# A change to a kernel

A Trainium2 kernel in raw Bass. Each change is traced through the code before it is run; then its result is given, and at the end why.

## The inputs

From the reference program:

~~~python
D_MODEL = 1024
BATCH = 1
SEQ = 256
DEPTH = 2
N_A_LAYERS = DEPTH // 2
N_B_LAYERS = DEPTH - N_A_LAYERS
MIX_W = D_MODEL
MEM_LEN = 256
MEM_HEADS = 4
MEM_HEAD_DIM = 64
MEM_W = MEM_HEADS * MEM_HEAD_DIM
SEQ_MIX_W = MIX_W - MEM_W
HGRN_EXPAND = 128
HGRN_HEADS = SEQ_MIX_W // HGRN_EXPAND
HGRN_DK = HGRN_EXPAND
HGRN_DV = SEQ_MIX_W // HGRN_HEADS
HGRN_CHUNK = 64
SB_HEAD_DIM = 64
SB_HEADS = SEQ_MIX_W // SB_HEAD_DIM
SB_BLOCK = 128
A_IN_W = 4 * SEQ_MIX_W + MEM_W
B_IN_W = SEQ_MIX_W + MEM_W
N_GROUPS = 4
EXPERTS_PER_GROUP = 4
N_EXPERTS = N_GROUPS * EXPERTS_PER_GROUP
TOP_K_IN_GROUP = 2
D_EXPERT = 256
DEEPNORM_ALPHA = (2 * DEPTH) ** 0.25
DEEPNORM_BETA = (8 * DEPTH) ** -0.25
LN_EPS = 1e-5
RMS_EPS = 1e-6
DEPTH_2 = 1
N_MIXERS = 2
N_ATTN_LAYERS = (DEPTH_2 + N_MIXERS - 1) // N_MIXERS
N_SSM_LAYERS = DEPTH_2 // N_MIXERS
ATTN_HEAD_DIM = 64
ATTN_HEADS = D_MODEL // ATTN_HEAD_DIM
Q_BLOCK = 128
SSM_EXPAND = 2
SSM_D_INNER = SSM_EXPAND * D_MODEL
SSM_HEAD_DIM = 64
def setup_inputs(seed=0):
    out = dict(first_inputs(seed))
    for name, value in second_inputs(seed + 1).items():
        if name != "x":
            out[name + "_2"] = value
    return out
def setup_inputs(seed=0):
    import zlib
    import numpy as np
    out = dict(_drawn_inputs(seed))
    spreads = {}
    factors = {'mem': 3.185,
     'a_gnorm': 8.0,
     'w_mem_kv': 3.141,
     'b_group': 8.0,
     'b_router': 8.0,
     'ln_mix_b_2': 2.844,
     'ffn_conv_b_2': 8.0,
     'ln_ffn_b_2': 2.956,
     'ple_b_gate_2': 24.108}
    for name, (base, spread) in spreads.items():
        noise = np.random.default_rng([zlib.crc32(name.encode()), seed]).standard_normal(out[name].shape)
        drawn = base * np.exp(spread * noise) if base else spread * noise
        out[name] = __import__('jax').numpy.asarray(drawn.astype(out[name].dtype))
    for name, factor in factors.items():
        out[name] = (out[name] * factor).astype(out[name].dtype)
    return out
~~~

## The kernel

This version passes the check below. Parts that the changes do not touch are left out, as marked.

~~~python
import math
from contextlib import ExitStack
import concourse.bass as bass
from concourse import mybir
F32 = mybir.dt.float32
F32R = mybir.dt.float32r
I32 = mybir.dt.int32
I8 = mybir.dt.int8
ALU = mybir.AluOpType
ACT = mybir.ActivationFunctionType
AX = mybir.AxisListType.X
P = 128
D = 1024
T = 256
TB = T // P
KC = D // P
SEQ_W = 768
MEM_W = 256
# ... lines 19 to 34 left out
HALF = 2048
RING = 4
# ... lines 37 to 43 left out
AT = {}
_at = 0
for _name, _k in _sizes:
    AT[_name] = _at
# ... lines 48 to 51 left out
G_AT = {0: 0, 1: 2, 2: 4, 3: 7}
# ... lines 53 to 58 stand in the diff
_order = []
# ... lines 60 to 88 left out
def drained_by(name, who):
    upto = _order[:_order.index(name) + 1]
# ... lines 91 to 93 left out
    last = {}
# ... lines 95 to 100 left out
        self.eng, self.sem, self.n, self.dyn = eng, sem, 0, None
# ... lines 102 to 108 left out
    def link(self, ins):
        self.did(ins)
        self.settle()
    def enter(self, i, per):
        self.dyn, self.at, self.per = i * per, self.n, per
# ... lines 114 to 116 left out
def build(nc, a, out, FAST_LIMIT=0):
    ctx = ExitStack()
    with ctx:
# ... lines 120 to 122 left out
        def sem(name):
            if name not in sems:
                sems[name] = ctx.enter_context(nc.semaphore(name))
            return sems[name]
        raw = sb("raw", [P, RING, HALF])
        w_hi = sb("w_hi", [P, RING, HALF], F32R)
        w_lo = sb("w_lo", [P, RING, HALF], F32R)
        x_res = sb("x_res", [P, TB, D])
        xt_hi = sb("xt_hi", [P, KC, T], F32R)
        xt_lo = sb("xt_lo", [P, KC, T], F32R)
        mixed = sb("mixed", [P, TB, D])
        gain = sb("gain", [P, 2, D])
# ... lines 135 to 140 left out
        mem_k = sb("mem_k", [P, 2, 2, T])
        mem_v = sb("mem_v", [P, 2, TB, MEM_W])
# ... lines 143 to 147 left out
        before = sb("before", [P, P])
        upto = sb("upto", [P, P])
# ... lines 150 to 168 left out
        rstd = sb("rstd", [P, 16])
# ... lines 170 to 175 left out
        psum = ctx.enter_context(nc.psum_tensor("psum", [P, 8, 512], F32))
        def ar(at, *dims):
            n = 1
            for d in dims:
                n *= d
            v = arena[:, at:at + n]
            if len(dims) == 2:
                v = v.rearrange("p (a b) -> p a b", a=dims[0])
# ... lines 184 to 193 stand in the diff
        consts = sem("consts")
        consts_r = sem("consts_r")
        hi_split = sem("hi_split")
        lo_split = sem("lo_split")
        half_used = sem("half_used")
        drained_a, drained_v = sem("drained_a"), sem("drained_v")
        tr_done, tr_hi, tr_lo = sem("tr_done"), sem("tr_hi"), sem("tr_lo")
        small_h, small_l = sem("small_h"), sem("small_l")
        ln_done = sem("ln_done")
        var_ready, rstd_ready = sem("var_ready"), sem("rstd_ready")
        def w_half(h, part):
            return part[:, h % RING, :]
        block = ctx.enter_context(nc.Block())
        @block.sync
        def _(sp):
# ... lines 209 to 233 left out
            def experts(layer):
# ... lines 235 to 239 left out
                with sp.Fori(0, GROUPS) as g:
                    for n, (kind, j, half) in enumerate(GROUP_ORDER):
                        sp.wait_ge(lo_split, g * PER_G + (h + n - RING + 1))
# ... lines 243 to 250 left out
                            send(slot, [(v[:, i, :], wd[g, j, :, i, :]) for i in range(2)])
# ... lines 252 to 271 stand in the diff
            for j in range(3):
# ... lines 273 to 280 left out
            for layer in range(2):
# ... lines 282 to 293 left out
                else:
# ... lines 295 to 298 left out
                    sp.wait_ge(sem("mixed_ready"), 4)
# ... lines 300 to 305 stand in the diff
                    put(tm(wc, 2 * D + 512 * j, half))
# ... lines 307 to 309 left out
            for half in range(2):
# ... lines 311 to 319 stand in the diff
            for j in range(FC // 2):
# ... lines 321 to 325 left out
            for j in range(2):
                for half in range(2):
# ... lines 328 to 338 stand in the diff
            pool.memset(zeros_r[:].bitcast(F32), 0.0).then_inc(sem("zeros_set"), 1)
# ... lines 340 to 417 left out
        pl_s = ar(0, 4, 512)
# ... lines 419 to 460 left out
        def h_bank(j, dense):
            if dense:
# ... lines 463 to 465 left out
            return psum[:, 6 + c, :].rearrange("p (k t) -> p k t", t=P)
# ... lines 467 to 473 stand in the diff
        @block.tensor
        def _(pe):
            def mm(o, l, r, start, stop, skip=False):
                return pe.matmul(o, l, r, start=start, stop=stop, skip_group_check=skip)
# ... lines 478 to 482 left out
            def passes(hi, lo, whi, wlo):
                return ((hi, whi), (hi, wlo), (lo, whi))
            def nothing(share):
                pass
            def fm_half(name, xh, xl, s=None, after=nothing):
                h, _, banks, _ = UNITS[name]
                free(name)
                if h:
                    pe.wait_ge(lo_split, h + 1)
# ... lines 492 to 510 stand in the diff
                    tm256_block(name, b, xh, xl, after)
            def tm256_block(name, b, xh, xl, after=nothing, ks=range(KC)):
                h, _, banks, _ = UNITS[name]
                pe.wait_ge(lo_split, h + 1)
                wh, wl = (w_half(h, w).rearrange("p (k n) -> p k n", k=8) for w in (w_hi, w_lo))
                for k in ks:
                    ts = slice(P * b, P * b + P)
# ... lines 518 to 520 left out
                    if (b, k) == (1, KC - 1):
                        last.then_inc(half_used, 1)
                    after((KC * b + k + 1) / (2 * KC))
            def tm_half(h, half, banks, xh, xl, after=nothing):
                pe.wait_ge(lo_split, h + 1)
                wh, wl = (w_half(h, w).rearrange("p (k n) -> p k n", k=4) for w in (w_hi, w_lo))
                for b in range(TB):
                    for kk in range(4):
                        k = 4 * half + kk
                        ts = slice(P * b, P * b + P)
# ... lines 531 to 535 left out
            def tm_block(h, half, b, bank, xh, xl):
                pe.wait_ge(lo_split, h + 1)
                wh, wl = (w_half(h, w).rearrange("p (k n) -> p k n", k=4) for w in (w_hi, w_lo))
                ts = slice(P * b, P * b + P)
                for kk in range(4):
                    k = 4 * half + kk
                    for i, (x, w) in enumerate(passes(xh[:, k, ts], xl[:, k, ts], wh[:, kk, :], wl[:, kk, :])):
                        last = mm(psum[:, bank, :], x, w, k == 0 and i == 0, k == KC - 1 and i == 2, skip=True)
                if b:
                    last.then_inc(half_used, 1)
                return last
            def turn(s, src, chunk0, n=4):
                if s >= 2:
                    pe.wait_ge(tr_lo, s - 1)
                bank = 4 + 2 * (s % 2)
                for c in range(n):
                    for b in range(TB):
                        k = chunk0 + c
                        last = pe.transpose(psum[:, bank + c // 2, T * (c % 2) + P * b:T * (c % 2) + P * b + P],
                                            src[:, b, P * k:P * k + P], ident[:])
# ... lines 556 to 563 stand in the diff
            def keep_busy(n, bank):
                for _ in range(n):
                    mm(psum[:, bank, :], zeros_r[:], zeros_r[:].rearrange("p (o n) -> p o n", o=1)
                       .to_broadcast([P, 4, P]), True, True)
            def split_ready(s):
                pe.wait_ge(tr_lo, s + 1)
# ... lines 570 to 655 left out
            for p in range(3):
                for hh in range(2):
                    h = 2 * p + hh
                    cs = slice(P * h, P * h + P)
# ... lines 660 to 686 left out
            def project_chunks(layer, ks, b, js=(0, 1)):
                taken, chunks = (sem("b_taken"), B_CHUNK) if layer == 1 else (sem("fox_taken"), list(range(KC)))
                order = O_ROWS[layer][0] + O_ROWS[layer][1]
                for j in js:
                    for k in ks:
                        half = 0 if k in O_ROWS[layer][0] else 1
                        kk = O_ROWS[layer][half].index(k)
                        h = AT[f"O{layer}"] + 2 * half + j
                        pe.wait_ge(lo_split, h + 1)
                        pe.wait_ge(taken, chunks.index(k) + 1)
                        wh, wl = (w_half(h, w).rearrange("p (k n) -> p k n", k=4)[:, kk, :] for w in (w_hi, w_lo))
                        ts = slice(P * b, P * b + P)
# ... lines 699 to 701 left out
                        if b and kk == 3:
                            last.then_inc(half_used, 1)
                return last
            def finish_projection(layer):
                project_chunks(layer, O_ROWS[layer][1][3:], 0).then_inc(sem("o_done"), 1)
                for j in range(2):
# ... lines 708 to 714 stand in the diff
                    if k % 4 == 0:
                        split_ready(s + 2 * b + k // 4)
                    for i, x in enumerate((xt_hi, xt_lo)):
# ... lines 718 to 721 left out
            def logits_back(n, both, bank):
# ... lines 723 to 727 left out
                last.then_inc(sem("logits"), 1)
            def start_sums(c):
                for b in range(TB):
                    for i, x in enumerate((mt_hi, mt_lo)):
                        at = D * b + 512 * c
                        mm(psum[:, 2 * b + c, :], ident_r[:], x[:].rearrange("p k t -> p (k t)")[:, at:at + 512],
                           i == 0, False, skip=True)
            def experts(layer):
# ... lines 736 to 766 left out
                def gather(i):
                    pe.wait_ge(s["perm_ready"], i + 1)
                    for q in range(2):
                        for b in range(TB):
# ... lines 771 to 780 stand in the diff
                                for x in (mt_hi, mt_lo):
                                    xv = x[:].rearrange("p k t -> p (k t)")
                                    last = mm(o, xv[:, D * b + P * k:D * b + P * k + P], perm[:, b, :],
                                              n == 0, n == 3)
                                    n += 1
# ... lines 786 to 793 stand in the diff
                                      r_gate[:, b, bass.ds(i * 2 + q, 1), :].rearrange("p a e -> p (a e)"),
# ... lines 795 to 815 left out
                def group(i, q, dense):
                    nb = TB if dense else 1
                    e0 = 16 * layer
                    def gu_bank(j, b):
                        return 4 + 2 * (j % 2) + b if dense else 4 + j % 2
                    def gate_up(j):
                        if j == 3 or j == 2 and dense:
# ... lines 823 to 837 stand in the diff
                                                                      wh[:, kk, :], wl[:, kk, :])):
                                        last = mm(psum[:, gu_bank(j, b), :], x, w, k == 0 and n == 0,
                                                  k == KC - 1 and n == 2)
                            last.then_inc(half_used, 1)
# ... lines 842 to 849 left out
                    def down(j):
# ... lines 851 to 854 left out
                        wh, wl = (w_half(h, w).rearrange("p (k n) -> p k n", k=2) for w in (w_hi, w_lo))
                        for c in range(2):
                            for b in range(nb):
                                for f in range(2):
                                    ts = slice(P * b, P * b + P)
# ... lines 860 to 869 left out
                        last.then_inc(half_used, 1)
# ... lines 871 to 885 left out
# ... lines 886 to 896 stand in the diff
# ... lines 897 to 901 left out
                    for b in range(TB):
                        for c in range(2):
                            last = mm(psum[:, 2 * b + c, :], zeros_r[:], zeros_row, False, True, skip=True)
# ... lines 905 to 911 stand in the diff
            pe.wait_ge(small_l, 1)
            pe.wait_ge(sem("both_ready"), 1)
            project(SETS["O0"])
# ... lines 915 to 1046 left out
                    pe.wait_ge(sem("fox_taken"), p - 2)
# ... lines 1048 to 1078 left out
                    pe.wait_ge(sem("fox_taken"), 6)
# ... lines 1080 to 1088 left out
            def row_block(h, b, xh, xl, bank, first, last_one):
                pe.wait_ge(lo_split, h + 1)
                wh, wl = (w_half(h, w).rearrange("p (k n) -> p k n", k=2) for w in (w_hi, w_lo))
                ts = slice(P * b, P * b + P)
# ... lines 1093 to 1117 left out
            def up_pair(j, h, i=None):
                for q in range(2):
                    pe.wait_ge(lo_split, h + q + 1 if i is None else i * 4 + (h + q + 1))
# ... lines 1121 to 1130 left out
                down_block(j, 1)
# ... lines 1132 to 1149 stand in the diff
            done = [0]
            def fn(o, i, f, **kw):
                return act.activation(o, i, f, **kw)
            def round_to(upto):
                while done[0] < min(upto, HALVES):
                    h = done[0]
                    act.wait_ge(raw_in[h % RING], 32 * (h // RING + 1))
                    if h >= RING:
                        act.wait_ge(half_used, h - RING + 1)
                    fn(w_half(h, w_hi), w_half(h, raw), ACT.Copy).then_inc(hi_split, 1)
                    done[0] += 1
            def used(h):
                round_to(h + 1 + AHEAD)
                act.wait_ge(half_used, h + 1)
            def split_set(s, n=4):
                act.wait_ge(tr_done, s + 1)
                dst, c0 = (mt_hi, 4 * (s - 2)) if s in (2, 3) else (mt_hi, 0) if s == SETS["p"] else (xt_hi, 4 * (s % 2))
                fn(dst[:, c0:c0 + n, :].rearrange("p k t -> p (k t)"),
                   psum[:, 4 + 2 * (s % 2):4 + 2 * (s % 2) + n // 2, :].rearrange("p b n -> p (b n)"), ACT.Copy)\
                    .then_inc(tr_hi, 1)
            def split_block(s, b):
                for c in range(2):
                    act.wait_ge(tr_done, s + 2 * b + c + 1)
                    fn(of_block(xt_hi, b)[:, c, :, :], turned(b)[:, c, :, :], ACT.Copy).then_inc(tr_hi, 1)
# ... lines 1174 to 1179 stand in the diff
                .then_inc(small_in, 16)
# ... lines 1181 to 1199 stand in the diff
                used(AT["A_F"] + j)
# ... lines 1201 to 1205 left out
                fn(k, k, ACT.Exp).then_inc(sem("k_ready"), 1)
# ... lines 1207 to 1212 stand in the diff
            def a_drain(name):
# ... lines 1214 to 1267 left out
            def experts(layer):
# ... lines 1269 to 1279 left out
                fn(logits_t[0:40, :], psum[0:40, 6, 0:T], ACT.Copy).then_inc(sem("logits_copied"), 1)
# ... lines 1281 to 1286 left out
                load = act.value_load(load_max[0:1, 0:1], min_val=0, max_val=T)
# ... lines 1288 to 1296 stand in the diff
                    fn(slot_gate[:].rearrange("p q e -> p (q e)"), psum[:, 5, 0:8], ACT.Copy)\
                        .then_inc(s["gates_out"], 1)
                def group(i, q, dense):
                    nb = TB if dense else 1
                    mark = [3]
                    def rnd(upto):
                        while mark[0] < upto:
                            h = base + mark[0]
                            act.wait_ge(raw_in[h % RING],
                                        of_group(i, q, 32 * (h // RING + 1), 32 * PER_G // RING))
                            act.wait_ge(half_used, of_group(i, q, h - RING + 1, PER_G))
                            fn(w_half(h, w_hi), w_half(h, raw), ACT.Copy).then_inc(hi_split, 1)
                            mark[0] += 1
                    def used_g(n):
                        rnd(n + 1 + AHEAD)
                        act.wait_ge(half_used, of_group(i, q, base + n + 1, PER_G))
# ... lines 1313 to 1439 left out
            def fox_pt(p):
# ... lines 1441 to 1443 left out
                fn(c_pt[:, p % 2, :, :], psum[:, slot(p):slot(p) + 2, 0:384], ACT.Copy).then_inc(sem("fox_pt"), 1)
# ... lines 1445 to 1456 left out
            split_set(SETS["p"], n=2)
            split_block(SETS["L4"], 0)
# ... lines 1459 to 1464 stand in the diff
                    return n if i is None else i * per + n
                if i is None:
                    used(h)
                else:
                    hh = h + 3
                    act.wait_ge(raw_in[hh % RING], at(32 * (hh // RING + 1), 32))
                    act.wait_ge(half_used, at(hh - RING + 1, 4))
                    fn(w_half(hh, w_hi), w_half(hh, raw), ACT.Copy).then_inc(hi_split, 1)
                    act.wait_ge(half_used, at(h + 1, 4))
# ... lines 1474 to 1495 left out
            def row_round(j):
                if j >= 4:
                    act.wait_ge(half_used, AT["DN"] + j - 3)
                q = 2 * (j % 4)
                fn(mt_hi[:, q:q + 2, :].rearrange("p k t -> p (k t)"), ff_a[:, 2 * j:2 * j + 2, :]
                   .rearrange("p k t -> p (k t)"), ACT.Copy).then_inc(sem("fa_hi"), 1)
# ... lines 1502 to 1510 left out
            act.preload_act_table_set("sigmoid_and_others")
# ... lines 1512 to 1520 stand in the diff
            done = [0]
            def split_half(h, up):
                dve.wait_ge(hi_split, up)
                return dve.tensor_tensor(w_half(h, w_lo), w_half(h, raw), w_half(h, w_hi).bitcast(F32),
                                         ALU.subtract).then_inc(lo_split, 1)
            def split_to(upto):
                while done[0] < min(upto, HALVES):
                    h = done[0]
                    if h >= RING:
                        dve.wait_ge(half_used, h - RING + 1)
                    split_half(h, h + 1)
                    done[0] += 1
            def used(h, ahead=AHEAD):
                split_to(h + 1 + ahead)
                dve.wait_ge(half_used, h + 1)
            def rest(o, whole, hi):
                return dve.tensor_tensor(o, whole, hi.bitcast(F32), ALU.subtract)
            def split_set(s, n=4):
                dve.wait_ge(tr_hi, s + 1)
                if s in (2, 3):
                    hi, lo, c0 = mt_hi, mt_lo, 4 * (s - 2)
                elif s == SETS["p"]:
                    hi, lo, c0 = mt_hi, mt_lo, 0
                else:
                    hi, lo, c0 = xt_hi, xt_lo, 4 * (s % 2)
                flat = "p k t -> p (k t)"
                rest(lo[:, c0:c0 + n, :].rearrange(flat),
                     psum[:, 4 + 2 * (s % 2):4 + 2 * (s % 2) + n // 2, :].rearrange("p b n -> p (b n)"),
                     hi[:, c0:c0 + n, :].rearrange(flat)).then_inc(tr_lo, 1)
            def split_block(s, b):
                for c in range(2):
                    dve.wait_ge(tr_hi, s + 2 * b + c + 1)
                    rest(of_block(xt_lo, b)[:, c, :, :], turned(b)[:, c, :, :], of_block(xt_hi, b)[:, c, :, :])\
                        .then_inc(tr_lo, 1)
# ... lines 1555 to 1566 left out
            dve.tensor_copy(bias_sb_r[:], bias_sb[:])
# ... lines 1568 to 1583 stand in the diff
            own.link(dve.tensor_tensor(c_pick[:], ident[:, 0:16], ident[:, 32:48], ALU.add))
            dve.tensor_scalar(c_pick[:], c_pick[:].bitcast(F32), -1.0, None, ALU.mult)\
                .then_inc(sem("pick_ready"), 1)
            for j in range(3):
# ... lines 1588 to 1591 left out
                dve.scalar_tensor_tensor(pair(hk, j), lf, math.log(HG_SCALE), psum[:, j, :], ALU.add, ALU.subtract)\
                    .then_inc(drained_v, 1)
                dve.tensor_tensor_scan(pair(hG, j), reset64[:], lf, 0.0, ALU.mult, ALU.add)\
                    .then_inc(sem("g_ready"), 1)
# ... lines 1596 to 1601 stand in the diff
                p, i = divmod(st, STEPS)
# ... lines 1603 to 1628 left out
            def a_scale(st):
# ... lines 1630 to 1636 left out
                if i == len(LEVELS):
                    x3 = x.rearrange("p (h t) -> p h t", h=2)
                    lo, up = slice(0, P), slice(P, T)
# ... lines 1640 to 1689 left out
            def mem_take(layer, h, bank):
# ... lines 1691 to 1693 left out
                at = SEQ_W + 64 * h
# ... lines 1695 to 1713 left out
            for p in range(3):
# ... lines 1715 to 1726 left out
                if p:
# ... lines 1728 to 1734 stand in the diff
                    cs = slice(512 * c, 512 * c + 512)
                    own.did(dve.scalar_tensor_tensor(x_res[:, b, cs], x_res[:, b, cs], alpha, psum[:, 2 * b + c, :],
                                                     ALU.mult, ALU.add))
# ... lines 1738 to 1744 left out
                def scale(b):
                    x, g = x_res[:, b, :], gain[:, 0, :]
                    src = x
                    if whole:
                        x, g = (v.rearrange("p (c n) -> p c n", c=2) for v in (x, g))
# ... lines 1750 to 1759 stand in the diff
                        measure(b, 0)
                        measure(b, 1)
# ... lines 1762 to 1767 stand in the diff
                        if n % 2 == 0:
                            dve.nop().then_inc(drained_v, 1)
                        measure(b, 1)
# ... lines 1771 to 1783 stand in the diff
                    split_to(h + ((4, 6), (5, 5), (5, 5))[layer][b])
                    if b and layer == 2:
                        split_set(SETS["p"], n=2)
                    if b == 0:
                        dve.wait_ge(sem("o_done"), layer + 1)
                    else:
                        dve.wait_ge(half_used, h + 4)
# ... lines 1791 to 1808 left out
            def route(layer):
# ... lines 1810 to 1814 left out
                dve.wait_ge(sem("logits"), layer + 1)
# ... lines 1816 to 1854 left out
                dve.nop().then_inc(sem("gated"), 1)
            def experts(layer):
                base, e0 = AT[f"E{layer}"], 16 * layer
                s = {n: sem(f"{n}{layer}") for n in MOE_SEMS}
# ... lines 1859 to 1868 stand in the diff
                    def spl(upto):
                        while mark[0] < upto:
                            h = base + mark[0]
                            dve.wait_ge(half_used, of_group(i, q, h - RING + 1, PER_G))
                            split_half(h, of_group(i, q, h + 1, PER_G))
                            mark[0] += 1
                    def used_g(n):
                        spl(n + 1 + AHEAD)
                        dve.wait_ge(half_used, of_group(i, q, base + n + 1, PER_G))
# ... lines 1878 to 1990 left out
            dve.wait_ge(sem("logits"), 3)
# ... lines 1992 to 2100 left out
            def downed(b):
                if b == 0:
                    dve.wait_ge(sem("down_b0"), 1)
                else:
                    dve.wait_ge(half_used, AT["DN"] + FC // 2)
# ... lines 2106 to 2126 stand in the diff
         "ln_ffn_g", "ln_ffn_b", "w_gate", "w_up", "w_down", "p_2", "attn_w_in_2", "attn_b_f_2", "attn_w_out_2",
# ... lines 2128 to 2154 left out
~~~

## The check

Each version is built for the chip and then run in the instruction-level simulator with its race detector on. The run must end, and the outputs must be finite and agree with the reference within bounds. A version can fail by a data race, a semaphore race, a deadlock, NaN or inf, wrong values, a read of memory that it has not written, or a refusal by the build. The simulator fills memory that was never written with NaN and refuses most reads of bytes that still belong to an earlier tile. The race detector takes semaphore waits and drains, with what follows from them, as order. Queue order serves between TensorE's matmuls and transposes, except in the row-tile case below; on another engine it does not order a compute instruction's write after an earlier compute instruction's read, whatever the distance. It also counts as data races, when nothing orders them, two engines on one PSUM bank and 32-partition quadrant, reads included; two matmuls from different row tiles of one tiling mode into one bank and quadrant; and two Pool instructions in which different Q7 cores both read or both write the same 16 partitions, the cores being counted from each operand's start partition. A wait on an engine's compute instruction covers its earlier compute instructions. Most reads of SBUF or PSUM bytes last written under another tensor's name are refused, padding included.

## Change 1, to the kernel above

~~~diff
--- before.py
+++ after.py
@@ -53,6 +53,7 @@
 D_AT = {0: 6, 1: 9, 2: 10, 3: 11}
 PER_G = len(GROUP_ORDER)
 START = 2
+GATE_TILES = [(0, 0, 512), (0, 512, 512), (1, 0, 512), (1, 512, 256), (1, 768, 256)]
 SETS = {"x": 0, "mem": 2, "O0": 4, "L0": 6, "L1": 10, "L2": 14, "L3": 18, "p": 22, "L4": 23, "L5": 27}
 O_ROWS = {1: ((0, 1, 6, 7), (2, 3, 4, 5)), 2: ((0, 1, 2, 3), (4, 5, 6, 7))}
 UNITS = {}
@@ -184,10 +185,12 @@
             elif len(dims) == 3:
                 v = v.rearrange("p (a b c) -> p a b c", a=dims[0], b=dims[1])
             return v
-        small_w = ar(0, 3, 160)
+        small_w = ar(7680, 3, 160)
         bias_sb, bias_fox = ar(1536, P), ar(1664, P)
         logits_t = ar(8192, T)
         pl_bias = ar(7680, D)
+        p_in_t = ar(8704, TB, 256)
+        pp = [mem_k[:].rearrange("p l c t -> p (l c t)"), mem_v[:].rearrange("p l m c -> p (l m c)")]
         raw_in = [sem(f"raw_in{i}") for i in range(RING)]
         mem_in, small_in, gain_in = sem("mem_in"), sem("small_in"), sem("gain_in")
         p_in, gnorm_in, c_moved, out_in = sem("p_in"), sem("gnorm_in"), sem("c_moved"), sem("out_in")
@@ -252,20 +255,19 @@
                 h += GROUPS * PER_G
             def gains(g, b, n):
                 if n:
-                    sp.wait_ge(ln_done, 2 * n)
+                    sp.wait_ge(ln_done, 4 * n)
                 for i, v in enumerate((g, b)):
                     sp.dma_start(gain[:, i, :], v.rearrange("(o d) -> o d", o=1).to_broadcast([P, D]))\
                         .then_inc(gain_in, 16)
             wa = a["a_w_in"][0]
             first = fm(wa, SEQ_W)(raw[:, 0, :])
-            sp.dma_start(*first[0]).then_inc(sem("first_in"), 16)
-            sp.dma_start(*first[1]).then_inc(raw_in[0], 16)
-            sp.nop().then_inc(raw_in[0], 16)
-            h = 1
             for c in range(2):
                 cs = slice(512 * c, 512 * c + 512)
                 sp.dma_start(x_res[:, :, cs], a["x"][0].rearrange("(b p) d -> p b d", p=P)[:, :, cs])\
                     .then_inc(sem(f"x_in{c}"), 16)
+                sp.dma_start(*first[c]).then_inc(raw_in[0] if c else sem("first_in"), 16)
+            sp.nop().then_inc(raw_in[0], 16)
+            h = 1
             for j in range(1, 3):
                 put(fm(wa, SEQ_W + 256 * j))
             sp.dma_start(mixed[:], a["mem"][0].rearrange("(b p) d -> p b d", p=P)).then_inc(mem_in, 16)
@@ -300,6 +302,7 @@
                 gains(a["ln_mix_g"][layer], a["ln_mix_b"][layer], 2 * layer)
                 experts(layer)
                 gains(a["ln_ffn_g"][layer], a["ln_ffn_b"][layer], 2 * layer + 1)
+            sp.dma_start(p_in_t, a["p_2"][0, 0].rearrange("(b p) d -> p b d", p=P)).then_inc(p_in, 16)
             wc = a["attn_w_in_2"][0]
             for j in range(2):
                 for half in range(2):
@@ -311,9 +314,8 @@
                 for j in range(2):
                     put(tm(a["attn_w_out_2"][0], 512 * j, half))
             put(rows(a["ple_w_proj_2"][0], 0))
-            sp.wait_ge(sem("fox_taken"), 8)
-            sp.dma_start(mixed[:, :, 0:256], a["p_2"][0, 0].rearrange("(b p) d -> p b d", p=P)).then_inc(p_in, 16)
             gains(a["ln_mix_g_2"][0], a["ln_mix_b_2"][0], 4)
+            sp.wait_ge(sem("logits"), 3)
             sp.dma_start(pl_bias, a["ple_b_gate_2"][0].rearrange("(o d) -> o d", o=1).to_broadcast([P, D]))\
                 .then_inc(sem("pl_bias_in"), 16)
             wu2 = a["ffn_w_up_2"][0]
@@ -328,11 +330,11 @@
                     put(tm(a["ple_w_gate_2"][0], 512 * j, half))
             assert h == HALVES
             out_v = out[0].rearrange("(b p) d -> p b d", p=P)
-            for n in range(2 * TB):
+            for n, (b, at, width) in enumerate(GATE_TILES):
                 sp.wait_ge(sem("result"), n + 1)
-                b, cs = n // 2, slice(512 * (n % 2), 512 * (n % 2) + 512)
+                cs = slice(at, at + width)
                 sp.dma_start(out_v[:, b, cs], x_res[:, b, cs]).then_inc(out_in, 16)
-            sp.wait_ge(out_in, 16 * 2 * TB)
+            sp.wait_ge(out_in, 16 * len(GATE_TILES))
         @block.gpsimd
         def _(pool):
             own = Tally(pool, sem("pool_own"))
@@ -467,7 +469,7 @@
         def again(b):
             return psum[:, 4 + 2 * b:6 + 2 * b, :].rearrange("p c (k t) -> p c k t", t=P)
         def slots_x(v):
-            return v.rearrange("p b (k t) -> p (b k) t", t=2 * P)
+            return v.rearrange("p (k t) -> p k t", t=2 * P)
         def small_parts(part):
             both = [(r_w[:, l, :, part, :], small_w[:, l, :].rearrange("p (k e) -> p k e", k=KC)) for l in range(2)]
             return both + [(f_w[:, :, part, :], small_w[:, 2, 0:128].rearrange("p (k e) -> p k e", k=KC))]
@@ -492,19 +494,21 @@
                 fm_products(h, banks[0], xh, xl, s, after)
             def fm_products(h, bank, xh, xl, s=None, after=nothing):
                 wh, wl = (w_half(h, w).rearrange("p (k n) -> p k n", k=8) for w in (w_hi, w_lo))
-                for c in range(2):
-                    for k in range(KC):
-                        if s is not None and c == 0 and k % 4 == 0:
-                            if h == 0:
-                                pe.wait_ge(*((sem("first_lo"), 1) if k == 0 else (lo_split, 1)))
-                            split_ready(s + k // 4)
-                        ws = slice(P * c, P * c + P)
-                        for i, (x, w) in enumerate(passes(xh[:, k, :], xl[:, k, :], wh[:, k, ws], wl[:, k, ws])):
-                            last = mm(psum[:, bank, T * c:T * c + T], w, x, c == 0 and k == 0 and i == 0,
-                                      c == 1 and k == KC - 1 and i == 2, skip=True)
-                        if (c, k) == (1, KC - 1):
-                            last.then_inc(half_used, 1)
-                        after((KC * c + k + 1) / (2 * KC))
+                order = [(c, k) for c in range(2) for k in range(KC)]
+                if s is not None:
+                    order.sort(key=lambda v: v[1] // 4)
+                for n, (c, k) in enumerate(order):
+                    if s is not None and c == 0 and k % 4 == 0:
+                        if h == 0:
+                            pe.wait_ge(*((sem("first_lo"), 1) if k == 0 else (lo_split, 1)))
+                        split_ready(s + k // 4)
+                    ws = slice(P * c, P * c + P)
+                    for i, (x, w) in enumerate(passes(xh[:, k, :], xl[:, k, :], wh[:, k, ws], wl[:, k, ws])):
+                        last = mm(psum[:, bank, T * c:T * c + T], w, x, n == 0 and i == 0,
+                                  n == 2 * KC - 1 and i == 2, skip=True)
+                    if n == 2 * KC - 1:
+                        last.then_inc(half_used, 1)
+                    after((n + 1) / (2 * KC))
             def tm256(name, xh, xl, after=nothing):
                 free(name)
                 for b in range(TB):
@@ -556,8 +560,9 @@
                 last.then_inc(tr_done, 1)
             def turn_block(s, n, b):
                 pe.wait_ge(tr_lo, s)
-                pe.wait_ge(ln_done, 2 * n + b + 1)
                 for k in range(KC):
+                    if k % 4 == 0:
+                        pe.wait_ge(ln_done, 4 * n + 2 * b + k // 4 + 1)
                     last = pe.transpose(turned(b)[:, k // 4, k % 4, :], x_res[:, b, P * k:P * k + P], ident[:])
                     if k % 4 == 3:
                         last.then_inc(tr_done, 1)
@@ -708,7 +713,7 @@
                     project_chunks(layer, O_ROWS[layer][1], 1, (j,))
                     if layer == 2 and j == 0:
                         pe.wait_ge(p_in, 16)
-                        turn(SETS["p"], mixed, 0, n=2)
+                        turn(SETS["p"], p_in_t, 0, n=2)
             n_logits = [0]
             def logits_of(w, n, s, b, bank):
                 for k in range(KC):
@@ -771,10 +776,10 @@
                             last = pe.transpose(psum[:, 6, T * q + P * b:T * q + P * b + P],
                                                 perm[:, b, P * q:P * q + P].bitcast(F32), ident[:])
                     last.then_inc(s["turned_perm"], 1)
-                    for r in range(2):
-                        if r:
+                    for r in range(4):
+                        if r == 2:
                             pe.wait_ge(s["perm_out"], i + 1)
-                        for k in range(4 * r, 4 * r + 4):
+                        for k in range(2 * r, 2 * r + 2):
                             o = psum[:, 4 + k // 2, T * (k % 2):T * (k % 2) + T]
                             n = 0
                             for b in range(TB):
@@ -786,8 +791,8 @@
                         last.then_inc(s["gathered"], 1)
                 def gates_of(i):
                     pe.wait_ge(sem("gated"), layer + 1)
-                    pe.wait_ge(s["xg_hi"], i * 2 + 1)
-                    pe.wait_ge(s["xg_lo"], i * 2 + 1)
+                    pe.wait_ge(s["xg_hi"], i * 4 + 2)
+                    pe.wait_ge(s["xg_lo"], i * 4 + 2)
                     for q in range(2):
                         for b in range(TB):
                             last = mm(psum[:, 5, 4 * q:4 * q + 4], perm[:, b, P * q:P * q + P].bitcast(F32),
@@ -823,15 +828,15 @@
                             pe.wait_ge(sem("ht_hi_ready"), of_group(i, q, e0 + j - 1, PER_GROUP))
                             pe.wait_ge(sem("ht_lo_ready"), of_group(i, q, e0 + j - 1, PER_GROUP))
                         for half in range(2):
-                            if j == 0 and q == 0 and not dense:
-                                pe.wait_ge(s["xg_hi"], i * 2 + (half + 1))
-                                pe.wait_ge(s["xg_lo"], i * 2 + (half + 1))
                             h = base + G_AT[j] + half
                             pe.wait_ge(lo_split, of_group(i, q, h + 1, PER_G))
                             wh, wl = (w_half(h, w).rearrange("p (k n) -> p k n", k=4) for w in (w_hi, w_lo))
                             for b in range(nb):
                                 for kk in range(4):
                                     k = 4 * half + kk
+                                    if j == 0 and q == 0 and not dense and kk % 2 == 0:
+                                        pe.wait_ge(s["xg_hi"], i * 4 + (k // 2 + 1))
+                                        pe.wait_ge(s["xg_lo"], i * 4 + (k // 2 + 1))
                                     at = P * b if dense else P * q
                                     ts = slice(at, at + P)
                                     for n, (x, w) in enumerate(passes(xt_hi[:, k, ts], xt_lo[:, k, ts],
@@ -886,11 +891,11 @@
                     down(3)
                     if q and not dense:
                         scatter(i, 1)
+                gather(0)
                 with pe.If(load > FAST_LIMIT):
-                    gather(0)
                     pe.wait_ge(s["perm_out"], 1)
-                    pe.wait_ge(s["xg_hi"], 2)
-                    pe.wait_ge(s["xg_lo"], 2)
+                    pe.wait_ge(s["xg_hi"], 4)
+                    pe.wait_ge(s["xg_lo"], 4)
                     for b in range(TB):
                         for k in range(KC):
                             last = pe.transpose(again(b)[:, k // 4, k % 4, :], x_res[:, b, P * k:P * k + P], ident[:])
@@ -905,7 +910,8 @@
                         last.then_inc(sem("moe_done"), 1)
                 with pe.Else():
                     for i in range(PAIRS):
-                        gather(i)
+                        if i:
+                            gather(i)
                         gates_of(i)
                         for q in range(2):
                             group(i, q, False)
@@ -1132,18 +1138,28 @@
             for b in range(TB):
                 for j in range(FC // 2 - 2, FC // 2):
                     down_block(j, b)
-            def gate_tile(b, j):
-                for half in range(2):
-                    split_ready(SETS["L5"] + 2 * b + half)
-                    last = tm_block(AT["PG"] + 2 * j + half, half, b, 2 * b + j, xt_hi, xt_lo)
-                if b == 0:
-                    last.then_inc(sem("gate_b0"), 1)
+            def gate_tile(n):
+                b, at, width = GATE_TILES[n]
+                ts = slice(P * b, P * b + P)
+                o = psum[:, 2 * b + at // 512, at % 512:at % 512 + width]
+                for k in range(KC):
+                    h = AT["PG"] + 2 * (at // 512) + k // 4
+                    if k % 4 == 0:
+                        split_ready(SETS["L5"] + 2 * b + k // 4)
+                        pe.wait_ge(lo_split, h + 1)
+                    ws = slice(at % 512, at % 512 + width)
+                    wh, wl = (w_half(h, w).rearrange("p (k n) -> p k n", k=4)[:, k % 4, ws] for w in (w_hi, w_lo))
+                    for i, (x, w) in enumerate(passes(xt_hi[:, k, ts], xt_lo[:, k, ts], wh, wl)):
+                        last = mm(o, x, w, k == 0 and i == 0, k == KC - 1 and i == 2, skip=True)
+                last.then_inc(sem("gate_done"), 1)
+            pe.wait_ge(sem("pp_out"), 1)
+            keep_busy(3, 4)
             turn_block(SETS["L5"], 5, 0)
-            gate_tile(0, 0)
+            keep_busy(4, 4)
+            gate_tile(0)
             turn_block(SETS["L5"], 5, 1)
-            gate_tile(0, 1)
-            for j in range(2):
-                gate_tile(1, j)
+            for n in range(1, len(GATE_TILES)):
+                gate_tile(n)
         @block.scalar
         def _(act):
             own = Tally(act, sem("act_own"))
@@ -1174,6 +1190,14 @@
             def copy_unit(name, dst, bank, scale=1.0, f=ACT.Copy):
                 used(UNITS[name][0] + UNITS[name][1] - 1)
                 fn(dst, psum[:, bank, 0:dst.free_size()], f, scale=scale).then_inc(drained_a, 1)
+            act.preload_act_table_set("natural_log_exp_and_others")
+            act.wait_ge(sem("first_in"), 16)
+            fn(w_hi[:, 0, 0:HALF // 2], raw[:, 0, 0:HALF // 2], ACT.Copy).then_inc(sem("first_hi"), 1)
+            split_set(0)
+            act.wait_ge(raw_in[0], 32)
+            fn(w_hi[:, 0, HALF // 2:], raw[:, 0, HALF // 2:], ACT.Copy).then_inc(hi_split, 1)
+            done[0] = 1
+            split_set(1)
             act.dma_start(small_w[:, 0:2, :], a["r_weights"]).then_inc(small_in, 16)
             act.dma_start(small_w[:, 2, 0:128], a["f_weights"]).then_inc(small_in, 16)
             act.dma_start(r_bias[:], a["r_bias"].rearrange("(o l) e -> o l e", o=1).to_broadcast([P, 2, 20]))\
@@ -1181,19 +1205,7 @@
             act.dma_start(f_bias[:], a["attn_b_f_2"].to_broadcast([P, 16])).then_inc(small_in, 16)
             act.dma_start(conv[:], a["conv"]).then_inc(small_in, 16)
             act.dma_start(gain[:, 0, 0:SEQ_W], a["a_gnorm"].to_broadcast([P, SEQ_W])).then_inc(gnorm_in, 16)
-            act.preload_act_table_set("natural_log_exp_and_others")
-            act.wait_ge(sem("first_in"), 16)
-            fn(w_hi[:, 0, 0:HALF // 2], raw[:, 0, 0:HALF // 2], ACT.Copy).then_inc(sem("first_hi"), 1)
-            act.wait_ge(raw_in[0], 32)
-            fn(w_hi[:, 0, HALF // 2:], raw[:, 0, HALF // 2:], ACT.Copy).then_inc(hi_split, 1)
-            done[0] = 1
-            split_set(0)
-            split_set(1)
             round_to(3)
-            act.wait_ge(small_in, 80)
-            for v, w in small_parts(0):
-                last = fn(v, w, ACT.Copy)
-            last.then_inc(small_h, 1)
             def pair(v, p):
                 return v[:, 2 * p:2 * p + 2, :].rearrange("p h t -> p (h t)")
             for j in range(3):
@@ -1207,6 +1219,10 @@
                 if j == 0:
                     split_set(2)
                     split_set(3)
+                    act.wait_ge(small_in, 80)
+                    for v, w in small_parts(0):
+                        last = fn(v, w, ACT.Copy)
+                    last.then_inc(small_h, 1)
             for j in range(3):
                 act.wait_ge(sem("g_ready"), j + 1)
                 copy_unit(f"A_Q{j}", pair(hq, j), UNITS[f"A_Q{j}"][2][0], f=ACT.Silu)
@@ -1288,9 +1304,9 @@
                 def gather(i):
                     act.wait_ge(s["turned_perm"], i + 1)
                     fn(perm_t[:].rearrange("p q t -> p (q t)"), psum[:, 6, :], ACT.Copy).then_inc(s["perm_out"], 1)
-                    for r in range(2):
-                        act.wait_ge(s["gathered"], i * 2 + (r + 1))
-                        fn(xt_hi[:, 4 * r:4 * r + 4, :], slots_x(psum[:, 4 + 2 * r:6 + 2 * r, :]), ACT.Copy)\
+                    for r in range(4):
+                        act.wait_ge(s["gathered"], i * 4 + (r + 1))
+                        fn(xt_hi[:, 2 * r:2 * r + 2, :], slots_x(psum[:, 4 + r, :]), ACT.Copy)\
                             .then_inc(s["xg_hi"], 1)
                 def gates_of(i):
                     act.wait_ge(s["slot_gates"], i + 1)
@@ -1459,6 +1475,10 @@
             round_to(AT["UP"] + 2)
             split_block(SETS["L4"], 1)
             round_to(AT["UP"] + 3)
+            act.wait_ge(half_used, AT["PP"] + 1)
+            for b in range(TB):
+                last = fn(pp[b], psum[:, 4 + 2 * b:6 + 2 * b, :].rearrange("p c n -> p (c n)"), ACT.Copy)
+            last.then_inc(sem("pp_out"), 1)
             def ff_pair(j, i=None):
                 h = AT["UP"] + 2 * j
                 def at(n, per):
@@ -1512,9 +1532,10 @@
             split_block(SETS["L5"], 0)
             round_to(HALVES)
             split_block(SETS["L5"], 1)
-            for n in range(2 * TB):
+            for n, (b, at, width) in enumerate(GATE_TILES):
                 act.wait_ge(sem("pl_sum"), n + 1)
-                fn(pl_s[:, n, :], pl_s[:, n, :], ACT.Sigmoid).then_inc(sem("pl_gate"), 1)
+                s = pl_s[:, 2 * b + at // 512, at % 512:at % 512 + width]
+                fn(s, s, ACT.Sigmoid).then_inc(sem("pl_gate"), 1)
         @block.vector
         def _(dve):
             own = Tally(dve, sem("dve_own"))
@@ -1568,16 +1589,12 @@
             dve.tensor_copy(bias_fox_r[:], bias_fox[:]).then_inc(consts_r, 1)
             dve.wait_ge(sem("first_hi"), 1)
             rest(w_lo[:, 0, 0:HALF // 2], raw[:, 0, 0:HALF // 2], w_hi[:, 0, 0:HALF // 2]).then_inc(sem("first_lo"), 1)
+            split_set(0)
             dve.wait_ge(hi_split, 1)
             rest(w_lo[:, 0, HALF // 2:], raw[:, 0, HALF // 2:], w_hi[:, 0, HALF // 2:]).then_inc(lo_split, 1)
             done[0] = 1
-            split_set(0)
             split_set(1)
             split_to(3)
-            dve.wait_ge(small_h, 1)
-            for n, ((lo, whole), (hi, _)) in enumerate(zip(small_parts(1), small_parts(0))):
-                last = rest(lo, whole, hi)
-            last.then_inc(small_l, 1)
             dve.tensor_tensor(r_both[0:40, :], ident[0:40, 0:20], ident[0:40, 20:40], ALU.add)
             dve.tensor_tensor(f_both[0:32, :], ident[0:32, 0:16], ident[0:32, 16:32], ALU.add)\
                 .then_inc(sem("both_ready"), 1)
@@ -1596,6 +1613,10 @@
                 if j == 0:
                     split_set(2)
                     split_set(3)
+                    dve.wait_ge(small_h, 1)
+                    for (lo, whole), (hi, _) in zip(small_parts(1), small_parts(0)):
+                        last = rest(lo, whole, hi)
+                    last.then_inc(small_l, 1)
             def chunks(p):
                 return hG[:, 2 * p:2 * p + 2, :].rearrange("p h (c t) -> p h c t", t=64)
             def a_logs(st):
@@ -1728,7 +1749,7 @@
                     last.then_inc(sem("mixed_ready"), 1)
                 if p == 1:
                     split_to(AT["O0"] + 1)
-            def norm(n, alpha, ready, whole=False, then=None, upto=0):
+            def norm(n, alpha, ready, then, whole=False, upto=0):
                 first = 3 + 2 * n
                 eps = LN_EPS / alpha ** 2 if whole else LN_EPS
                 def add(b, c):
@@ -1750,10 +1771,12 @@
                         src = psum[:, 2 * b:2 * b + 2, :]
                     own.link(dve.scalar_tensor_tensor(x, src, mv[:, b, 0:1], g, ALU.subtract, ALU.mult))
                 def shift(b):
-                    x = x_res[:, b, :]
                     dve.wait_ge(rstd_ready, first + b + 1)
-                    dve.scalar_tensor_tensor(x, x, rstd[:, b:b + 1], gain[:, 1, :], ALU.mult, ALU.add)\
-                        .then_inc(ln_done, 1)
+                    for c in range(2):
+                        cs = slice(512 * c, 512 * c + 512)
+                        x = x_res[:, b, cs]
+                        dve.scalar_tensor_tensor(x, x, rstd[:, b:b + 1], gain[:, 1, cs], ALU.mult, ALU.add)\
+                            .then_inc(ln_done, 1)
                 for b in range(TB):
                     ready(b)
                     if whole:
@@ -1762,6 +1785,8 @@
                     else:
                         add(b, 0)
                         add(b, 1)
+                        if b and n == 5:
+                            split_block(then, 0)
                         own.settle(1)
                         measure(b, 0)
                         own.settle(1)
@@ -1771,13 +1796,12 @@
                     own.settle()
                     gather_stats(b)
                     dve.wait_ge(gain_in, 32 * (n + 1))
-                    if b and then is not None:
+                    if b and n != 5:
                         split_block(then, 0)
                     scale(b)
                     shift(b)
                 split_to(upto)
-                if then is not None:
-                    split_block(then, 1)
+                split_block(then, 1)
             def projected(layer):
                 def ready(b):
                     h = AT[f"O{layer}"]
@@ -1859,10 +1883,10 @@
                 split_to(base + START)
                 load = dve.value_load(load_max[0:1, 0:1], min_val=0, max_val=T)
                 def gather(i):
-                    for r in range(2):
-                        dve.wait_ge(s["xg_hi"], i * 2 + (r + 1))
-                        rest(xt_lo[:, 4 * r:4 * r + 4, :], slots_x(psum[:, 4 + 2 * r:6 + 2 * r, :]),
-                             xt_hi[:, 4 * r:4 * r + 4, :]).then_inc(s["xg_lo"], 1)
+                    for r in range(4):
+                        dve.wait_ge(s["xg_hi"], i * 4 + (r + 1))
+                        rest(xt_lo[:, 2 * r:2 * r + 2, :], slots_x(psum[:, 4 + r, :]),
+                             xt_hi[:, 2 * r:2 * r + 2, :]).then_inc(s["xg_lo"], 1)
                 def group(i, q, dense):
                     nb = TB if dense else 1
                     mark = [3 if q else START]
@@ -2106,21 +2130,20 @@
             norm(5, ALPHA_2, downed, then=SETS["L5"], upto=HALVES)
             dve.wait_ge(sem("pl_bias_in"), 16)
             def gate_sum(n):
-                b, j = n // 2, n % 2
-                if b:
-                    dve.wait_ge(half_used, AT["PG"] + 2 * j + 2)
-                else:
-                    dve.wait_ge(sem("gate_b0"), j + 1)
-                dve.tensor_tensor(pl_s[:, n, :], psum[:, 2 * b + j, :], pl_bias[:, 512 * j:512 * j + 512], ALU.add)\
-                    .then_inc(sem("pl_sum"), 1)
+                b, at, width = GATE_TILES[n]
+                cs = slice(at % 512, at % 512 + width)
+                dve.wait_ge(sem("gate_done"), n + 1)
+                dve.tensor_tensor(pl_s[:, 2 * b + at // 512, cs], psum[:, 2 * b + at // 512, cs],
+                                  pl_bias[:, at:at + width], ALU.add).then_inc(sem("pl_sum"), 1)
             def gate_out(n):
-                b, j = n // 2, n % 2
-                cs = slice(512 * j, 512 * j + 512)
+                b, at, width = GATE_TILES[n]
+                cs = slice(at, at + width)
+                s = pl_s[:, 2 * b + at // 512, at % 512:at % 512 + width]
                 dve.wait_ge(sem("pl_gate"), n + 1)
-                own.link(dve.tensor_tensor(pl_s[:, n, :], pl_s[:, n, :], psum[:, 4 + 2 * b + j, :], ALU.mult))
-                dve.tensor_tensor(x_res[:, b, cs], x_res[:, b, cs], pl_s[:, n, :], ALU.add)\
-                    .then_inc(sem("result"), 1)
-            for n in range(2 * TB):
+                own.link(dve.tensor_tensor(s, s, pp[b][:, cs], ALU.mult))
+                dve.tensor_tensor(x_res[:, b, cs], x_res[:, b, cs], s, ALU.add).then_inc(sem("result"), 1)
+            dve.wait_ge(sem("pp_out"), 1)
+            for n in range(len(GATE_TILES)):
                 gate_sum(n)
                 gate_out(n)
 _FULL = ["x", "mem", "a_w_in", "a_gnorm", "b_w_in", "w_kv_shared", "w_mem_kv", "w_o", "ln_mix_g", "ln_mix_b",
~~~

### Trace

1. Hunks in order.
- `GATE_TILES`: five output tiles `(b, at, width)`.
- `small_w` goes to arena 7680..8160; new `p_in_t` at 8704..9216; `pp` aliases `mem_k` and `mem_v`.
- SP: `ln_done` is waited at 4 per norm; the x and first-weight DMAs alternate; `p_2` goes to `p_in_t`; `pl_bias` is gated by `logits` 3; five output DMAs.
- `slots_x` takes one bank.
- `fm_products` uses a sorted order.
- `turn_block` waits per half; `turn` of "p" reads `p_in_t`.
- The gather runs in four rounds; `gather(0)` is hoisted above the If; the waits become `i * 4 + ...`.
- PE tail: `gate_tile(n)`, `keep_busy` on bank 4, `pp_out`, `gate_done`.
- ACT: start reordered, small parts later, four gather rounds, copy into `pp`, sigmoid per tile.
- DVE: start and small parts reordered, `shift` in halves, `then` required, gather, `gate_sum`, `gate_out`.

2. Start. ACT waits `first_in` 16, casts the first half, then `split_set(0)` waits `tr_done` 1. Could that block the weight path? The transposes need x and the identity, not `hi_split`. `raw_in[0]` gets 16 from the DMA and 16 from the nop, and is waited at 32. DVE mirrors it: `first_lo`, `tr_lo` 1, `lo_split` 1, `tr_lo` 2. PE consumes in that order: `first_lo`, `split_ready(0)`, then at k=4 `lo_split` 1 and `split_ready(1)`. No cycle.

3. `fm_products` with s: the order is (0,0..3), (1,0..3), (0,4..7), (1,4..7). Does c=1 at k=0..3 read unsplit weights? The layout is k-major with 256 columns each, so k<4 is elements 0..1023, the part that `first_lo` covers. Start is set at n=0 only. It clears the bank's bits, so the first c=1 matmul overwrites. n=15 is (1,7), which carries stop and `half_used`. Right.

4. `small_w`: `small_in` receives 16 from each of five DMAs = 80, the waited value. ACT reads after `split_set(3)` and increments `small_h`; DVE waits it after its own `split_set(3)`. PE waits `small_l` only before `project`. No cycle shows. Other tenants of arena 7680..8160 at that time stand in left-out lines.

5. `ln_done`: `shift(b)` increments twice, so a norm gives 4. `turn_block` waits 4n+2b+1, then 4n+2b+2; for n=5, b=1 these are 23 and 24. `gains` at n waits 4n, after every gain read of norm n-1. The counts agree.

6. Gather, i=0: r=0..3 writes banks 4, 5, 6, 7. Bank 6 still holds the transposed permutation until ACT copies it; `if r == 2` waits `perm_out`, closing that. `slots_x(psum[:, 4 + r, :])` is [P,2,256], matching `xt_hi[:, 2r:2r+2, :]`. `gates_of` writes bank 5 and waits `xg` 2, which covers banks 4 and 5. Gate j=0 reads k=0,1 after 1, k=2,3 after 2, k=6,7 after 4. For i=1 the same values rise by 4. Dense waits 4 before reusing banks 4..7. Hoisting `gather(0)` leaves both branches one gather for i=0. This closes on the printed counts.

7. `p_in_t` is [P,2,256], and the turn uses columns 0..255. `pl_bias` covers 7680..8704, ending where `p_in_t` starts. It overlaps `logits_t` at 8192..8448; `logits` 3 is incremented by the back transposes that read it. Arena size and fox tenants are left out, so nothing rests on them.

8. `pp`: ACT waits `half_used` for PP+1, copies banks 4,5 and 6,7 (1024 fp32 each) into 1024-element views, then increments `pp_out`. PE waits `pp_out` before `keep_busy(3, 4)` writes bank 4; DVE waits `pp_out` before `gate_out` reads `pp`. Does `keep_busy` clobber `turned(0)`? The definition of `turned` is left out. In the version before, products stayed in banks 4..7 until `gate_out`, after the L5 turns, so `turned` lies elsewhere.

9. Norm 5: at b=1 DVE adds, then `split_block(L5, 0)` waits `tr_hi`. PE's turn of block 0 needs `ln_done` 21 and 22 from b=0 and `pp_out`, all earlier. No cycle.

10. Gate tiles by bank, `2 * b + at // 512`:
- tile 0: b=0, at 0, bank 0;
- tile 1: bank 1;
- tile 2: b=1, at 0, bank 2;
- tile 3: b=1, at 512, bank 3, columns 0..255;
- tile 4: b=1, at 768, 768//512=1, bank 3, columns 256..511.

Tiles 3 and 4 share a bank. Does anything hold tile 4 until DVE has read tile 3? PE's last matmul of tile 3 raises `gate_done` to 4. DVE's `gate_sum(3)` does `dve.wait_ge(sem("gate_done"), n + 1)`, i.e. 4, and reads `psum[:, 3, 0:256]`. PE enters `gate_tile(4)` at once. Its waits are `split_ready(L5 + 2)`, `lo_split` for PG+2, then `split_ready(L5 + 3)` and `lo_split` for PG+3. Tile 3 already passed all four. There is no wait on `pl_sum`. The loop `for n in range(1, len(GATE_TILES)): gate_tile(n)` adds none.

11. So 24 matmuls into bank 3 on all four quadrants stand unordered with a VectorE read of bank 3 on the same quadrants. Disjoint columns do not help: the Trainium skill's PSUM page says that a different address in the same bank and quadrant still collides, and asks for guards by bank and quadrant. Do the accumulation bits matter as well? Tile 4's start clears bits only, and tile 3 is complete, so values would stay right in an ordered world.

12. Could the old form have had this? Old tiles were one per bank, so each read met no later write to that bank. The 512-column split into two 256-column tiles creates the sharing. The other tiles stay clean: `gate_sum(0)` on bank 0 runs beside writes to banks 1..3. In SBUF, `pl_s` slices of tiles 3 and 4 are disjoint. The output DMAs read each slice of `x_res` after `result` n+1, and `out_in` ends at 80.

13. Weighing: start, gather, norm and `pp` counts close on the printed lines; arena overlaps cannot be judged. The bank 3 conflict is unordered on every schedule, since no semaphore leads from `gate_sum(3)` to `gate_tile(4)`. The forecast is a data race reported near the kernel's end, as a PSUM bank conflict between TensorE writing tile 4 and VectorE reading tile 3.

Verdict before the run: it fails with a data race (chance of passing: 5 in 100).

### Result

The version failed with a data race.

~~~text
PsumBankConflict: PSUM bank conflict (core 0): DVE READ(psum) and the earlier PE WRITE(psum) both use PSUM bank 3, partitions 0-31, and nothing orders them: the earlier instruction is PE instruction #6697 and engine DVE is only synchronized with PE instructions through #6678.
Prior Instruction I-7887 :  PE Matmult out=[dt.float32@psum_set+1792:[[4096, 128], [1, 256]]] in=[dt.float32r@w_hi_set+1280:[[8192, 128], [1, 256]], dt.float32r@xt_hi_set+1664:[[2048, 128], [1, 128]]] start_tensor_calc=False stop_tensor_calc=False tile_size=(128, 128) tile_position=(0, 0) 
Current Instruction I-12219 : DVE TensorTensor wait:S[gate_done]>=4 out=[dt.float32@arena_set+1536:[[9216, 128], [1, 256]]] in=[dt.float32@psum_set+1536:[[4096, 128], [1, 256]], dt.float32@arena_set+8192:[[9216, 128], [1, 256]]] op=AluOpType.add  update:S[pl_sum]++1
~~~

## Trying a fix

Steps 10 and 11 found this. The message's `gate_done` >= 4 is `gate_sum(3)`, reading bank 3 at 1536; PE #6697, writing 1792, is tile 4's nineteenth matmul past #6678, tile 3's last. Tile 4 needs its own bank; bank 5 is free after `pp_out`, and a `pl_sum` wait would stall PE.

~~~diff
--- before.py
+++ after.py
@@ -55,4 +55,5 @@
 START = 2
 GATE_TILES = [(0, 0, 512), (0, 512, 512), (1, 0, 512), (1, 512, 256), (1, 768, 256)]
+GATE_BANKS = [0, 1, 2, 3, 5]
 SETS = {"x": 0, "mem": 2, "O0": 4, "L0": 6, "L1": 10, "L2": 14, "L3": 18, "p": 22, "L4": 23, "L5": 27}
 O_ROWS = {1: ((0, 1, 6, 7), (2, 3, 4, 5)), 2: ((0, 1, 2, 3), (4, 5, 6, 7))}
@@ -1142,5 +1143,5 @@
                 b, at, width = GATE_TILES[n]
                 ts = slice(P * b, P * b + P)
-                o = psum[:, 2 * b + at // 512, at % 512:at % 512 + width]
+                o = psum[:, GATE_BANKS[n], at % 512:at % 512 + width]
                 for k in range(KC):
                     h = AT["PG"] + 2 * (at // 512) + k // 4
@@ -2134,5 +2135,5 @@
                 cs = slice(at % 512, at % 512 + width)
                 dve.wait_ge(sem("gate_done"), n + 1)
-                dve.tensor_tensor(pl_s[:, 2 * b + at // 512, cs], psum[:, 2 * b + at // 512, cs],
+                dve.tensor_tensor(pl_s[:, 2 * b + at // 512, cs], psum[:, GATE_BANKS[n], cs],
                                   pl_bias[:, at:at + width], ALU.add).then_inc(sem("pl_sum"), 1)
             def gate_out(n):
~~~

Tile 4 now writes bank 5 while `gate_sum(3)` reads bank 3, and `gate_sum(4)` reads bank 5 after `gate_done` 5. PE has waited `pp_out`, so ACT has finished copying bank 5; after that wait `keep_busy` uses only bank 4. Columns, counts and the SBUF slices stay. The risk is a left-out user of bank 5, unlikely since the old form kept products there to the end, or a later fault so far hidden. Chance of passing: 90 in 100.

The patched version passed the check.

The pass confirms that a bank of its own for tile 4 ends the conflict. The patched version was not run on a chip. The patch cures the fault without adding a wait, so PE may still run tile 4 beside `gate_sum(3)`. It keeps all five tiles and gives up one more PSUM bank. A PE wait for `pl_sum` 4 before tile 4 would also mend it, at the cost of that overlap.

## Why change 1 failed

The deciding rule comes from the Trainium skill's PSUM page: engines are kept apart by bank and 32-partition quadrant, not by address. Before the change each output tile had a bank to itself, so no PE write to a bank came after its tile was signalled.

A chip is exposed too: that page reports `PSUM_COLLISION` and mostly wrong read data for overlapping PE writes and VectorE reads, disjoint columns included. This kernel on a chip was not run.

The trace in hindsight. The forecast was right, and by the reported cause. Steps 10 and 11 decided it, and they hold.

Recounted: `ln_done` 21 to 24, `out_in` 5 · 16 = 80, `small_in` 5 · 16 = 80.

Step 8's claim that `turned` "lies elsewhere" is an inference from the earlier kernel, since its definition is left out. Steps 4 and 7 left the arena tenants open. The patched version passes with the same start, gather, norm and arena layout, which settles those doubts for the check.

To carry over. When an output tile is cut into narrower tiles with a completion signal each, compute each tile's PSUM bank and 32-partition quadrants. If two share a bank and a quadrant, look for a wait that holds the later TensorE write until the other engine has read the earlier tile, because disjoint columns do not separate them.
